# Layer-0 adaptive-norm modulation: the last column quarter is handled as two eighths, with its loads, PSUM accumulators, chunk order and PE turns regrouped

A Trainium2 kernel in raw Bass, reviewed for correctness before it was run.

## The reference

~~~python
import math
import jax
import jax.numpy as jnp
from jax import lax
import numpy as np
D_MODEL = 2048
BATCH = 1
SEQ = 256
DEPTH = 2
CHUNK = 64
GDN_HEADS = 8
GDN_HEAD_DIM = 128
GDN_WIDTH = GDN_HEADS * GDN_HEAD_DIM
GDN_CONV = 4
CONV_WIDTH = 1024
CONV_KERNEL = 31
ATT_HEADS = 8
ATT_KV_HEADS = 2
ATT_HEAD_DIM = 128
ATT_WIDTH = ATT_HEADS * ATT_HEAD_DIM
ATT_KV_WIDTH = ATT_KV_HEADS * ATT_HEAD_DIM
IDX_HEADS = 8
IDX_HEAD_DIM = 64
TOPK_MAX = 256
QBLOCK = 128
REL_BUCKETS = 32
REL_MAX_DIST = 128
N_BRANCH = 3
EPS = 1e-6
IN_SPLITS = (3 * GDN_WIDTH, GDN_WIDTH, GDN_HEADS, GDN_HEADS, 2 * CONV_WIDTH, CONV_WIDTH,
             ATT_WIDTH, ATT_KV_WIDTH, ATT_KV_WIDTH, ATT_WIDTH, IDX_HEADS * IDX_HEAD_DIM,
             IDX_HEAD_DIM, IDX_HEADS, N_BRANCH * D_MODEL)
N_IN = sum(IN_SPLITS)
kernel_name = 'hybrid_gdn_conformer_dsa_trunk'
def rms_norm(x, g):
    xf = x.astype(jnp.float32)
    y = xf * lax.rsqrt(jnp.mean(xf * xf, axis=-1, keepdims=True) + EPS)
    return (y * g.astype(jnp.float32)).astype(x.dtype)
def layer_norm(x, g, b):
    xf = x.astype(jnp.float32)
    mu = jnp.mean(xf, axis=-1, keepdims=True)
    var = jnp.mean(jnp.square(xf - mu), axis=-1, keepdims=True)
    y = (xf - mu) * lax.rsqrt(var + EPS)
    return (y * g.astype(jnp.float32) + b.astype(jnp.float32)).astype(x.dtype)
def l2_norm(x):
    xf = x.astype(jnp.float32)
    return xf * lax.rsqrt(jnp.sum(xf * xf, axis=-1, keepdims=True) + EPS)
def causal_depthwise_conv(x, w):
    k = w.shape[0]
    return lax.conv_general_dilated(
        x, w[:, None, :].astype(x.dtype), window_strides=(1,), padding=[(k - 1, 0)],
        dimension_numbers=('NWC', 'WIO', 'NWC'), feature_group_count=x.shape[-1])
def split_columns(p):
    outs = []
    start = 0
    for size in IN_SPLITS:
        outs.append(p[..., start:start + size])
        start += size
    return outs
def t5_bucket(rel):
    nb = REL_BUCKETS // 2
    max_exact = nb // 2
    offset = jnp.where(rel > 0, nb, 0)
    n = jnp.abs(rel)
    nf = jnp.maximum(n, 1).astype(jnp.float32)
    large = max_exact + (jnp.log(nf / max_exact) / math.log(REL_MAX_DIST / max_exact)
                         * (nb - max_exact)).astype(jnp.int32)
    large = jnp.minimum(large, nb - 1)
    return offset + jnp.where(n < max_exact, n, large)
def gated_delta_rule(q, k, v, g, beta):
    bsz, seq, nh, dk = q.shape
    dv = v.shape[-1]
    nc = seq // CHUNK
    f32 = jnp.float32
    def chunks(t):
        return t.astype(f32).reshape(bsz, nc, CHUNK, nh, -1).transpose(0, 1, 3, 2, 4)
    qc = chunks(q) * (dk ** -0.5)
    kc = chunks(k)
    vc = chunks(v)
    gc = jnp.cumsum(chunks(g[..., None])[..., 0], axis=-1)
    bc = chunks(beta[..., None])
    pos = jnp.arange(CHUNK)
    incl = pos[:, None] >= pos[None, :]
    strict = pos[:, None] > pos[None, :]
    decay = jnp.exp(jnp.where(incl, gc[..., :, None] - gc[..., None, :], -jnp.inf))
    kb = kc * bc
    a_strict = jnp.where(strict, jnp.einsum('bnhid,bnhjd->bnhij', kb, kc) * decay, 0.0)
    eye = jnp.eye(CHUNK, dtype=f32)
    t_inv = lax.linalg.triangular_solve(eye + a_strict, jnp.broadcast_to(eye, a_strict.shape),
                                        left_side=True, lower=True)
    u = t_inv @ (vc * bc)
    w = t_inv @ (kb * jnp.exp(gc)[..., None])
    intra = jnp.where(incl, jnp.einsum('bnhid,bnhjd->bnhij', qc, kc) * decay, 0.0)
    def step(state, inp):
        q_i, k_i, u_i, w_i, g_i, a_i = inp
        v_new = u_i - w_i @ state
        o_i = (q_i * jnp.exp(g_i)[..., None]) @ state + a_i @ v_new
        g_last = g_i[..., -1]
        k_dec = k_i * jnp.exp(g_last[..., None] - g_i)[..., None]
        state = state * jnp.exp(g_last)[..., None, None] + jnp.einsum('bhcd,bhce->bhde', k_dec, v_new)
        return state, o_i
    xs = tuple(jnp.moveaxis(t, 1, 0) for t in (qc, kc, u, w, gc, intra))
    s0 = jnp.zeros((bsz, nh, dk, dv), f32)
    _, o = lax.scan(step, s0, xs)
    return o.transpose(1, 0, 3, 2, 4).reshape(bsz, seq, nh, dv).astype(v.dtype)
def dsa_sparse_attention(q, k, v, q_idx, k_idx, w_idx, rel_bias):
    bsz, seq = q.shape[:2]
    topk = min(TOPK_MAX, seq // 4)
    nblk = seq // QBLOCK
    grp = ATT_HEADS // ATT_KV_HEADS
    key_pos = jnp.arange(seq)
    f32 = jnp.float32
    k_idx_f = k_idx.astype(f32)
    def block(i):
        start = i * QBLOCK
        qb = lax.dynamic_slice_in_dim(q, start, QBLOCK, axis=1)
        qib = lax.dynamic_slice_in_dim(q_idx, start, QBLOCK, axis=1).astype(f32)
        wib = lax.dynamic_slice_in_dim(w_idx, start, QBLOCK, axis=1).astype(f32)
        qpos = start + jnp.arange(QBLOCK)
        s_idx = jnp.einsum('bqhd,bsd->bqhs', qib, k_idx_f) * (IDX_HEAD_DIM ** -0.5)
        score = jnp.einsum('bqh,bqhs->bqs', wib * (IDX_HEADS ** -0.5), jax.nn.relu(s_idx))
        admissible = (key_pos[None, :] // CHUNK) <= (qpos[:, None] // CHUNK)
        score = jnp.where(admissible[None], score, -jnp.inf)
        _, sel = lax.top_k(score, topk)
        valid = (sel // CHUNK) <= (qpos[None, :, None] // CHUNK)
        kg = jax.vmap(lambda kk, ii: kk[ii])(k, sel).astype(f32)
        vg = jax.vmap(lambda vv, ii: vv[ii])(v, sel).astype(f32)
        qg = qb.reshape(bsz, QBLOCK, ATT_KV_HEADS, grp, ATT_HEAD_DIM).astype(f32)
        logits = jnp.einsum('bqhgd,bqnhd->bqhgn', qg, kg) * (ATT_HEAD_DIM ** -0.5)
        bias = rel_bias[t5_bucket(sel - qpos[None, :, None])].astype(f32)
        bias = bias.reshape(bsz, QBLOCK, topk, ATT_KV_HEADS, grp).transpose(0, 1, 3, 4, 2)
        logits = jnp.where(valid[:, :, None, None, :], logits + bias, -jnp.inf)
        p = jax.nn.softmax(logits, axis=-1)
        o = jnp.einsum('bqhgn,bqnhd->bqhgd', p, vg)
        return o.reshape(bsz, QBLOCK, ATT_WIDTH).astype(q.dtype)
    out = lax.map(block, jnp.arange(nblk))
    return out.transpose(1, 0, 2, 3).reshape(bsz, seq, ATT_WIDTH)
def setup_inputs(seed: int = 0) -> dict:
    key = jax.random.key(seed)
    ks = jax.random.split(key, 24)
    d = D_MODEL
    def nrm(k, shape, scale):
        return jax.random.normal(k, shape, jnp.float32) * scale
    return {
        'x': nrm(ks[0], (BATCH, SEQ, d), 1.0),
        'c': nrm(ks[1], (BATCH, d), 1.0),
        'rel_bias': nrm(ks[2], (REL_BUCKETS, ATT_HEADS), 0.5),
        'w_ada': nrm(ks[3], (DEPTH, d, 3 * d), 0.5 * d ** -0.5),
        'b_ada': nrm(ks[4], (DEPTH, 3 * d), 0.02),
        'norm_g': 1.0 + nrm(ks[5], (DEPTH, d), 0.02),
        'w_in': nrm(ks[6], (DEPTH, d, N_IN), d ** -0.5),
        'b_gate': nrm(ks[7], (DEPTH, N_BRANCH * d), 0.02),
        'conv_a_w': nrm(ks[8], (DEPTH, GDN_CONV, 3 * GDN_WIDTH), GDN_CONV ** -0.5),
        'a_log': jnp.log(jax.random.uniform(ks[9], (DEPTH, GDN_HEADS), jnp.float32, 1.0, 16.0)),
        'dt_bias': -4.0 + nrm(ks[10], (DEPTH, GDN_HEADS), 0.5),
        'gdn_norm_g': 1.0 + nrm(ks[11], (DEPTH, GDN_HEAD_DIM), 0.02),
        'w_proj_a': nrm(ks[12], (DEPTH, GDN_WIDTH, d), GDN_WIDTH ** -0.5),
        'conv_b_w': nrm(ks[13], (DEPTH, CONV_KERNEL, CONV_WIDTH), CONV_KERNEL ** -0.5),
        'conv_b_b': nrm(ks[14], (DEPTH, CONV_WIDTH), 0.02),
        'ln_b_g': 1.0 + nrm(ks[15], (DEPTH, CONV_WIDTH), 0.02),
        'ln_b_b': nrm(ks[16], (DEPTH, CONV_WIDTH), 0.02),
        'w_proj_b': nrm(ks[17], (DEPTH, CONV_WIDTH, d), CONV_WIDTH ** -0.5),
        'q_norm_g': 1.0 + nrm(ks[18], (DEPTH, ATT_HEAD_DIM), 0.02),
        'k_norm_g': 1.0 + nrm(ks[19], (DEPTH, ATT_HEAD_DIM), 0.02),
        'w_proj_c': nrm(ks[20], (DEPTH, ATT_WIDTH, d), ATT_WIDTH ** -0.5),
        'w_out': nrm(ks[21], (DEPTH, d, d), d ** -0.5),
    }
def reference(x, c, rel_bias, w_ada, b_ada, norm_g, w_in, b_gate, conv_a_w, a_log, dt_bias,
              gdn_norm_g, w_proj_a, conv_b_w, conv_b_b, ln_b_g, ln_b_b, w_proj_b, q_norm_g,
              k_norm_g, w_proj_c, w_out):
    bsz, seq, _ = x.shape
    f32 = jnp.float32
    cond = jax.nn.silu(c)
    for layer in range(DEPTH):
        shift, scale, gate = jnp.split((cond @ w_ada[layer] + b_ada[layer])[:, None, :], 3, axis=-1)
        h = rms_norm(x, norm_g[layer]) * (1.0 + scale) + shift
        (qkv_a, z_a, beta_raw, alpha_raw, glu_in, z_b, q_c, k_c, v_c, z_c,
         q_i, k_i, w_i, gate_raw) = split_columns(h @ w_in[layer])
        qkv_a = jax.nn.silu(causal_depthwise_conv(qkv_a, conv_a_w[layer]))
        q_a, k_a, v_a = (t.reshape(bsz, seq, GDN_HEADS, GDN_HEAD_DIM) for t in jnp.split(qkv_a, 3, axis=-1))
        beta = jax.nn.sigmoid(beta_raw.astype(f32))
        g = -jnp.exp(a_log[layer].astype(f32)) * jax.nn.softplus(alpha_raw.astype(f32) + dt_bias[layer])
        o_a = gated_delta_rule(l2_norm(q_a), l2_norm(k_a), v_a, g, beta)
        y_a = rms_norm(o_a, gdn_norm_g[layer]).reshape(bsz, seq, GDN_WIDTH) * jax.nn.silu(z_a)
        a_half, b_half = jnp.split(glu_in, 2, axis=-1)
        u = causal_depthwise_conv(a_half * jax.nn.sigmoid(b_half), conv_b_w[layer]) + conv_b_b[layer]
        y_b = jax.nn.silu(layer_norm(u, ln_b_g[layer], ln_b_b[layer])) * jax.nn.silu(z_b)
        q_c = rms_norm(q_c.reshape(bsz, seq, ATT_HEADS, ATT_HEAD_DIM), q_norm_g[layer])
        k_c = rms_norm(k_c.reshape(bsz, seq, ATT_KV_HEADS, ATT_HEAD_DIM), k_norm_g[layer])
        v_c = v_c.reshape(bsz, seq, ATT_KV_HEADS, ATT_HEAD_DIM)
        o_c = dsa_sparse_attention(q_c, k_c, v_c, q_i.reshape(bsz, seq, IDX_HEADS, IDX_HEAD_DIM),
                                   k_i, w_i, rel_bias)
        y_c = o_c * jax.nn.silu(z_c)
        g_a, g_b, g_c = jnp.split(jax.nn.sigmoid(gate_raw + b_gate[layer]), 3, axis=-1)
        merged = (g_a * (y_a @ w_proj_a[layer]) + g_b * (y_b @ w_proj_b[layer])
                  + g_c * (y_c @ w_proj_c[layer]))
        x = x + gate * (merged @ w_out[layer])
    return x
_drawn_inputs = setup_inputs
def setup_inputs(seed=0):
    import zlib
    import numpy as np
    out = dict(_drawn_inputs(seed))
    spreads = {}
    factors = {'rel_bias': 4.21,
     'b_ada': 3.475,
     'norm_g': 7.317,
     'b_gate': 8.0,
     'gdn_norm_g': 8.0,
     'conv_b_b': 8.0,
     'ln_b_g': 8.0,
     'ln_b_b': 8.0,
     'q_norm_g': 8.0,
     'k_norm_g': 8.0}
    for name, (base, spread) in spreads.items():
        noise = np.random.default_rng([zlib.crc32(name.encode()), seed]).standard_normal(out[name].shape)
        drawn = base * np.exp(spread * noise) if base else spread * noise
        out[name] = jnp.asarray(drawn.astype(out[name].dtype))
    for name, factor in factors.items():
        out[name] = (out[name] * factor).astype(out[name].dtype)
    return out
~~~

## The kernel before

This version passed the check below.

Parts that the change does not touch are left out, as marked.

~~~python
from contextlib import ExitStack
import math
import numpy as np
import concourse.bass as bass
from concourse import mybir
F32 = mybir.dt.float32
F32R = mybir.dt.float32r
ALU = mybir.AluOpType
ACT = mybir.ActivationFunctionType
AX = mybir.AxisListType
P = 128
D = 2048
T = 256
DEPTH = 2
KT = D // P
HEADS = 8
CHUNK = 64
NCH = T // CHUNK
TT = T // P
TAPS_A = 4
TAPS_B = 31
CW = 1024
CT = CW // P
KVH = 2
IH, IDIM = 8, 64
TOPK = 64
BUCKETS = 32
EPS = 1e-6
NEG = -3.0e38
TAKEN = -3.39e38
COL = {}
# ... lines 32 to 37 left out
N_IN = _at
MISC = IDIM + 3 * HEADS
MH = IDIM
HK = 2
GW = 512
HC = P * HK * GW
RING = 4
SPLITS = 4 * RING
STAGES = 8
G_IN = KT // HK
G_PR = CT // HK
GROUPS = 2 + 1 + 1 + 4 + 6 + 2 + 2 + 2 + 12 + 12 + 4
HCL = 36 * G_IN + 12 * G_PR
PAR = {}
# ... lines 52 to 57 left out
NP = _at
BASE = 16
LEVELS = 2
CON = {}
# ... lines 62 to 66 left out
NCONST = _at
# ... lines 68 to 106 left out
def trunk(nc, xt, cvec, rel_bias, w_ada, w_in, w_pa, w_pb, w_pc, w_out, b_gate, params, consts, hot, out):
    ctx = ExitStack()
    with ctx:
# ... lines 110 to 209 left out
        xs = sb("xs", 130, [KT, T])
        adaw = [sb(f"adaw{n}", at, [2, 2, GW]) for n, at in enumerate((154, 162, 187, 195))]
        modw = [sb("modw0", 146, [D]), sb("modw1", 162, [D])]
        acc = sb("acc", 170, [2, D])
        rst = sb("rst", 146, [T])
        sqs = sb("sqs", 154, [T])
# ... lines 216 to 218 left out
        ps = nc.alloc_psum_tensor("ps", [P, 8, 512], F32)
        pb = [ps[:, 4 + n, :] for n in range(4)]
        rstp = ps[:, 5, T:2 * T]
        skew = nc.dram_tensor("skew", (HEADS, P, 2 * T), F32, kind="Internal").ap()
        x1 = nc.dram_tensor("x1", (P, KT * T), F32, kind="Internal").ap()
        sems = {}
        def sem(name):
            if name not in sems:
                sems[name] = ctx.enter_context(nc.semaphore(name))
# ... lines 228 to 231 left out
        ident, ones = c_("ident"), c_("ones")
        def p_(layer, name, at=0, n=None):
            o, s = PAR[name]
            return par[:, layer, o + at:o + at + (n or s)]
# ... lines 236 to 238 left out
        gemm_free = [sem("gemm_free0"), sem("gemm_free1")]
        ada_landed = [sem(f"ada_landed{n}") for n in range(4)]
        mod_landed = [sem(f"mod_landed{n}") for n in range(2)]
        wi = w_in.rearrange("l (k p) n -> l p k n", p=P)
        wa = w_ada.rearrange("l (k p) n -> l p k n", p=P)
        wo = w_out.rearrange("l (k p) n -> l p k n", p=P)
        wp = {"a": w_pa.rearrange("l (k p) n -> l p k n", p=P), "b": w_pb.rearrange("l (k p) n -> l p k n", p=P),
              "c": w_pc.rearrange("l (k p) n -> l p k n", p=P)}
        GATE = {"a": 0, "b": 1, "c": 2}
        SHIFT, SCALE, GATING = 0, 1, 2
        def merged_ps(q):
            return ps[:, MERGED_B[q]:MERGED_B[q] + 2, :].rearrange("p b (c t) -> p (b c) t", t=T)
        TURN = G_IN + G_PR
        UNIT_A, UNIT_S = 4, 3
        UNIT_W = (UNIT_A, 7, 11, KT - 1, KT)
        ADA_SIDE = 2
        NORM = (2, 0, 1, 3)
        SCALE_AT = {(0, 4): 4, (0, 6): 5, (0, 7): 6, (1, 1): 7, (1, 3): 8, (1, 5): 9, (1, 7): 10,
                    (2, 1): 11, (2, 3): 12, (2, 5): 13, (2, 7): 14, (3, 0): 15}
        def mod_units(layer):
            first = layer * 3 * KT
            return first, first + KT, first + 2 * KT
        def turn_units(layer, br, last):
            if br == "b":
                part = (layer, GATING, UNIT_A) if not last else (layer + 1, SHIFT, 0)
            elif br == "a":
                part = (layer + 1, SHIFT, UNIT_A) if not last else (layer + 1, SCALE, 0)
            return part if br != "c" and part[0] < DEPTH else None
        CONV_EARLY, CONV_MISC = 23, 16
        GATING_T, SHIFT_T, SCALE_T, TILES_T, MERGED_T = 4, 8, 11, 15, 4
        MERGED_B = (0, 4, 6, 2)
        PREP_K, PREP_QK = 1, 6
        INV_X = [18, 21]
        INV_Y = [19, 22]
        HALF = CHUNK // 2
        CHUNKS = (slice(0, CHUNK), slice(CHUNK, 2 * CHUNK))
        def halves(ap, level, upper):
            w = BASE << level
            if len(ap.shape) == 2:
                return ap.rearrange("p (g u s) -> p g u s", u=2, s=w)[:, :, upper, :]
            return ap.rearrange("p m (g u s) -> p m g u s", u=2, s=w)[:, :, :, upper, :]
        block = ctx.enter_context(nc.Block())
        @block.sync
        def _(sp):
            sp.dma_start(craw[:], cvec).then_inc(sem("c_landed"), 16)
            sp.dma_start(con[:, 0:2 * P], consts[:, 0:2 * P]).then_inc(sem("con_landed"), 16)
            sp.dma_start(hotsb[0:BUCKETS, :], hot).then_inc(sem("hot_landed"), 16)
            sp.dma_start(rbt[0:BUCKETS, :], rel_bias).then_inc(sem("rb_landed"), 16)
            def masks_load():
                sp.dma_start(con[:, 2 * P:], consts[:, 2 * P:]).then_inc(sem("masks_landed"), 16)
            def ada_load(n):
                q, j = n // 8, n % 8
                if n >= 4:
                    sp.wait_ge(sem("ada_used"), n - 3)
                for part in (SHIFT, SCALE):
                    col = part * D + q * GW
                    sp.dma_start(adaw[j % 4][:, :, part], wa[0, :, 2 * j:2 * j + 2, col:col + GW]
                                 ).then_inc(ada_landed[j % 4], 16)
                if n == 2:
                    sp.dma_start(xs[:], xt.rearrange("p (k t) -> p k t", t=T)).then_inc(sem("x_landed"), 16)
                    sp.dma_start(par[:], params).then_inc(sem("par_landed"), 16)
            def store(layer):
                dst = out if layer == DEPTH - 1 else x1
                for j in range(4):
                    sp.wait_ge(sem("x_done"), 4 * layer + j + 1)
                    sp.dma_start(dst.rearrange("p (k t) -> p k t", t=T)[:, 4 * j:4 * j + 4], xs[:, 4 * j:4 * j + 4]
                                 ).then_inc(sem(f"stored{j}"), 16)
                for j in range(4):
                    sp.wait_ge(sem(f"stored{j}"), 16 * (layer + 1))
            for layer in range(DEPTH):
                h0 = layer * HCL
                def stream(src, col, k0, hc, slot):
                    if hc >= RING:
                        sp.wait_ge(sem("w_split"), hc - RING + 1)
                    sp.dma_start(raw[:, slot], src[layer, :, k0:k0 + HK, bass.ds(col, GW)]
                                 ).then_inc(raw_landed[slot], 16)
                def group(src, col, hc, n=G_IN, units=()):
                    for j in range(n):
                        stream(src, col, j * HK, hc + j, j % RING)
                        if j in units:
                            units[j]()
                def mod_load(l, part, kt, u, s):
                    sp.wait_ge(sem("mod_used"), u + 1)
                    sp.dma_start(modw[s][:], w_ada[l, bass.ds(kt * P, P), part * D:(part + 1) * D]
                                 ).then_inc(mod_landed[s], 16)
                hc = h0
                first, second = COL["glu"], COL["glu"] + CW
                if layer == 0:
                    chunks = [(col, j) for q in range(4) for col in (first, second, first + GW)
                              for j in range(2 * q, 2 * q + 2)]
                    def chunk(n):
                        col, j = chunks[n]
                        stream(wi, col, j * HK, n, n % RING)
                    for n in range(32):
                        ada_load(n)
                        for i, at in ((5, 10), (4, 9), (3, 7), (2, 6), (1, 4), (0, 2)):
                            if n >= at and (n - at) % 8 == 0 and n - at < 24:
                                chunk(6 * ((n - at) // 8) + i)
                    for i in range(18, 24):
                        chunk(i)
                    masks_load()
                    sp.wait_ge(sem("bias_row"), HEADS)
                    for h in range(HEADS):
                        sp.dma_start(skew[h], stage[h // 6][:, h % 6, :]).then_inc(sem("skew_stored"), 16)
                    hc += 24
                    group(wi, second + GW, hc)
                    hc += G_IN
                else:
                    for i in range(2):
                        group(wi, first + i * GW, hc)
                        if i == 0:
                            store(layer - 1)
                        group(wi, second + i * GW, hc + G_IN)
                        hc += 2 * G_IN
                for name, n in (("qc", 2), ("kc", 1), ("qi", 1)):
                    for g in range(n):
                        group(wi, COL[name] + g * GW, hc)
                        hc += G_IN
                        if name == "qc" and g == 0:
                            if layer == 0:
                                sp.wait_ge(sem("ada_used"), 32)
                            sp.dma_start(mraw[:, :, 0:IDIM + HEADS],
                                         wi[layer, :, :, COL["ki"]:COL["ki"] + IDIM + HEADS]
                                         ).then_inc(sem("misc_landed"), 16)
                            sp.dma_start(mraw[:, :, IDIM + HEADS:MISC],
                                         wi[layer, :, :, COL["beta"]:COL["beta"] + 2 * HEADS]
                                         ).then_inc(sem("misc_landed"), 16)
                    if name == "qc":
                        if layer > 0:
                            sp.wait_ge(sem("w_used"), h0 - 4 * G_IN + RING)
                        else:
                            sp.wait_ge(sem("skew_stored"), 16 * HEADS)
                        for qb in range(2):
                            keys = P * (qb + 1)
                            src = bass.AP(tensor=skew.tensor, offset=skew.offset + (T - 1 if qb == 0 else P - 1),
                                          ap=[[2 * T - 1, P], [2 * T * P, HEADS], [1, keys]])
                            dst = bias[:, 0:HEADS * P] if qb == 0 else bias[:, HEADS * P:]
                            sp.dma_start(dst.rearrange("p (h k) -> p h k", h=HEADS), src
                                         ).then_inc(sem("bias_landed"), 16)
                for name, n in (("qkv", 6), ("zc", 2)):
                    for i in range(n):
                        group(wi, i * GW + COL[name], i * G_IN + hc)
                    hc += n * G_IN
                passes = mod_units(layer)
                for br in "cba":
                    if br == "b":
# ... lines 385 to 387 left out
                        def first_unit(m):
                            sp.wait_ge(sem("o_sq"), layer + 1)
                            mod_load(layer, GATING, m, passes[0] + m, m % 2)
                        group(wi, COL["za"] + GW, hc + 3 * G_IN,
                              units={1: lambda: first_unit(0), 3: lambda: first_unit(1)})
                        hc += 4 * G_IN
                    def turn(i, last):
# ... lines 395 to 408 left out
                        group(wi, i * GW + (COL["gate"] + GATE[br] * D), i * TURN + hc, units=units)
                        sp.wait_ge(sem("gbias_free"), i + (12 * layer + 4 * "cba".index(br) + 1))
                        sp.dma_start(gbias[:], b_gate[layer:layer + 1, bass.ds(i * GW + GATE[br] * D, GW)
                                                      ].broadcast_to([P, GW])).then_inc(sem("gbias_landed"), 16)
                        group(wp[br], i * GW, i * TURN + (hc + G_IN), G_PR, units=units2)
                    for i in range(4):
                        turn(i, i == 3)
                    hc += 4 * TURN
                sp.wait_ge(sem("y_split"), 3 * (layer + 1))
                src = xt if layer == 0 else x1
                sp.dma_start(xs[:], src.rearrange("p (k t) -> p k t", t=T)).then_inc(sem("x_landed"), 16)
                for i in range(4):
                    units = {}
# ... lines 422 to 439 left out
        def _(act):
            A = nc.scalar
            def tanh_half(o, i, b=0.0):
                return A.activation(o, i, ACT.Tanh, bias=b, scale=0.5)
            def pairv(pair):
                return ps[:, 2 * pair:2 * pair + 2, :].rearrange("p b (c t) -> p (b c) t", t=T)
            def rounds(hc, n, s0=0):
                for j in range(n):
# ... lines 448 to 470 left out
            act.wait_ge(sem("x_landed"), 16)
            act.wait_ge(sem("eps_ready"), 1)
            for q in range(4):
                A.activation(merged[:, 4 * q:4 * q + 4], xs[:, 4 * q:4 * q + 4], ACT.Square
                             ).then_inc(sem("sq_ready"), 1)
            root_mean(0)
            act.sem_inc(sem("prep_wT"), 1)
            for layer in range(DEPTH):
                L1 = layer + 1
                hc = layer * HCL
                def h_high(q):
                    act.wait_ge(sem("gsc_ready"), q + 1)
                    for kt in range(4 * q, 4 * q + 4):
                        last = A.activation(ah[:, kt], merged[:, kt], ACT.Identity, bias=mods[:, kt:kt + 1],
                                            scale=gsc[:, kt:kt + 1])
                        if kt % 2:
                            last.then_inc(sem("hh_ready"), 1)
                def shifted_high(n):
                    act.wait_ge(sem("h_ready"), G_IN * (layer - 1) + n + 1)
                    for kt in range(2 * n, 2 * n + 2):
                        last = A.activation(ah[:, kt], merged[:, kt], ACT.Identity, bias=mods[:, kt:kt + 1])
                    last.then_inc(sem("hh_ready"), 1)
                if layer == 0:
                    for q in range(3):
                        rounds(hc, RING, hc % RING)
                        h_high(q)
                        rounds(hc + RING, 2, (hc + RING) % RING)
                        hc += 6
                    rounds(hc, 1, hc % RING)
                    h_high(3)
                    rounds(hc + 1, 5, (hc + 1) % RING)
                    hc += 6
                    act.wait_ge(sem("w_used"), hc)
                    A.copy(glt[:], pairv(0)).then_inc(gemm_free[0], 1)
                    rounds(hc, 2)
                    act.wait_ge(sem("w_used"), hc + 2)
                    tanh_half(pairv(1), pairv(1)).then_inc(sem("glt_ready"), 1)
                    rounds(hc + 2, 2, 2)
                    act.wait_ge(sem("w_used"), hc + RING)
                    A.copy(glt1[:], pairv(2)).then_inc(sem("glu_moved"), 1)
                    rounds(hc + RING, G_IN)
                    hc += RING + G_IN
                    act.wait_ge(sem("w_used"), hc)
                    tanh_half(pairv(3), pairv(3)).then_inc(sem("glt_ready"), 1)
                else:
# ... lines 516 to 519 left out
                    for i in range(2):
# ... lines 521 to 527 left out
                        tanh_half(pairv(1), pairv(1)).then_inc(sem("glt_ready"), 1)
                for n, dst in enumerate((qk[:, 0:4], qk[:, 4:8], None, qi[:])):
                    rounds(hc, G_IN)
                    hc += G_IN
# ... lines 532 to 537 left out
                    if n < 2:
                        A.activation(sqk[:, 4 * n:4 * n + 4], pairv(n), ACT.Square)
                        A.activation(dst, pairv(n), ACT.Copy, scale=p_(layer, "q_g")).then_inc(gemm_free[n], 1)
                    elif n == 2:
                        kpart = ps[:, 0, :].rearrange("p (c t) -> p c t", t=T)
# ... lines 543 to 775 left out
        def _(pe):
            M = nc.tensor
            def three(o, ls, rs, last, start):
# ... lines 779 to 781 left out
                return M.matmul(o, ll, rh, start=False, stop=last, skip_group_check=True)
            def gemm(hc, gn, pair, act_, n=G_IN, kv=False, before=None, quarter=None, tok=False):
                pe.wait_ge(gemm_free[pair], gn + 1)
                for j in range(n):
                    if quarter and j % quarter[2] == 0:
# ... lines 787 to 789 left out
                    for k in range(HK):
# ... lines 791 to 794 left out
                        for tt in range(TT if tok else 0):
                            t = slice(tt * P, (tt + 1) * P)
                            mm = three(ps[:, 2 * pair + tt, :], (mv[0][:, t], mv[1][:, t]),
                                       (wh[:, s, k], wl[:, s, k]), kt == n * HK - 1, kt == 0)
                        for ct in range(0 if tok else 4):
                            o = ps[:, 2 * pair + ct // 2, (ct % 2) * T:(ct % 2 + 1) * T]
                            last = kt == n * HK - 1
                            start = kt == 0 and ct % 2 == 0
                            if kv and ct >= 2:
                                tt = ct - 2
                                mm = three(o, (mv[0][:, tt * P:(tt + 1) * P], mv[1][:, tt * P:(tt + 1) * P]),
                                           (wh[:, s, k, T:2 * T], wl[:, s, k, T:2 * T]), last, start)
                            else:
                                c = slice(ct * P, (ct + 1) * P)
                                mm = three(o, (wh[:, s, k, c], wl[:, s, k, c]), mv, last, start)
                    mm.then_inc(sem("w_used"), 1)
            def part_gemm(hc, pair, act_, kt0, kts, n, paired=False):
                for kt in range(kt0, kt0 + kts):
                    if paired and kt % 2 == 0:
                        pe.wait_ge(sem("hT_ready"), kt // 2 + 1)
                    j = hc + (kt - kt0) // HK
                    if kt % HK == 0:
                        pe.wait_ge(sem("w_split"), j + 1)
                    s, k = j % RING, kt % HK
                    for ct in range(4):
                        o = ps[:, 2 * pair + ct // 2, (ct % 2) * T:(ct % 2 + 1) * T]
                        c = slice(ct * P, (ct + 1) * P)
                        mm = three(o, (wh[:, s, k, c], wl[:, s, k, c]), (act_[0][:, kt], act_[1][:, kt]),
                                   kt == n * HK - 1, kt == 0 and ct % 2 == 0)
                    if k == HK - 1:
                        mm.then_inc(sem("w_used"), 1)
            for n in range(RING):
# ... lines 827 to 839 left out
            pe.wait_ge(sem("hot_landed"), 16)
            for h in range(HEADS):
                pe.wait_ge(sem("rbb_ready"), h + 1)
                if h >= 4:
                    pe.wait_ge(sem("bias_row"), h - 3)
                M.matmul(ps[:, h % 4, :], rbb[0:BUCKETS, h % 4], hotsb[0:BUCKETS, :], start=True, stop=True
                         ).then_inc(sem("bias_mm"), 1)
            for q in range(4):
                sum_squares(0, q)
            def ada_sum(q):
                pe.wait_ge(sem("ada_summed"), q + 1)
                for part in (SHIFT, SCALE):
                    for j in range(4 * q, 4 * q + 4):
                        mm = M.matmul(pb[2][:, part * KT + j:part * KT + j + 1], acc[:, part, j * P:(j + 1) * P],
                                      ones[:, 0:1], start=True, stop=True)
                mm.then_inc(sem("ada_turned"), 1)
            def mod_sum(part, n):
                pe.wait_ge(sem("mod_turned"), n)
                by_quadrant = modr[:].rearrange("p (j q) -> p q j", q=4)
                for q in range(4):
                    mm = M.matmul(pb[0][32 * q:32 * q + 32, part * KT:(part + 1) * KT], c_("lane"), by_quadrant[:, q],
                                  start=True, stop=True)
                mm.then_inc(sem("mod_summed"), 1)
            H = (ah, al)
            Y = (yh, yl)
            for layer in range(DEPTH):
                L1 = layer + 1
                hc = layer * HCL
                gn = [layer * (GROUPS // 2 - 1)] * 2
                def group(pair, act_, n=G_IN, **kw):
                    nonlocal hc
                    gemm(hc, gn[pair], pair, act_, n, **kw)
                    hc += n
                    gn[pair] += 1
                if layer == 0:
                    for n in range(2):
                        pe.wait_ge(gemm_free[n], 1)
                    pe.wait_ge(sem("bias_row"), HEADS)
                    for q in range(4):
                        ada_sum(q)
                        for pair in range(3):
                            part_gemm(hc, pair, H, 4 * q, 4, G_IN, paired=pair == 0)
                            hc += 2
                    part_gemm(hc, 3, H, 0, KT, G_IN)
                    hc += G_IN
                    gn = [1, 1]
                else:
                    group(0, H, quarter=("hT_ready", G_IN * layer, 1))
                    group(1, H)
                    group(0, H)
                    group(1, H)
                group(0, H)
                group(1, H)
                group(0, H, kv=True)
                group(1, H)
# ... lines 895 to 916 left out
                def index_scores(qb):
# ... lines 918 to 925 left out
                    for h in range(IH):
                        r = slice(64 * (h % 2), 64 * (h % 2) + 64)
                        o = pb[2 * (h % 2) + h // 4][:, (h // 2 % 2) * T:(h // 2 % 2) * T + keys]
                        mm = M.matmul(o, qi[r, h // 2, qb * P:(qb + 1) * P], ki[r, 0:keys], start=True, stop=True)
# ... lines 930 to 1102 left out
                group(1, H)
                def gate_turns(branch, first, n, before=None, before_proj=None):
                    at = hc + first * TURN
                    with pe.Fori(0, n) as i:
# ... lines 1107 to 1113 left out
                def turn_merged(q):
# ... lines 1115 to 1119 left out
                    for ct in range(4):
                        for tt in range(TT):
                            at = (ct % 2) * T + tt * P
                            mm = M.transpose(ps[:, MERGED_B[q] + ct // 2, at:at + P],
                                             mtok[:, tt, q * GW + ct * P:q * GW + (ct + 1) * P], ident)
                    mm.then_inc(sem("merged_turned"), 1)
                gate_turns(3, 0, 1, before={GATING_T: [lambda: mod_sum(GATING, 3 * layer + 1)]})
# ... lines 1127 to 1145 left out
        def _(dve):
            V = nc.vector
            def done(s):
                V.drain().then_inc(sem(s), 1)
            def pairv(pair):
                return ps[:, 2 * pair:2 * pair + 2, :].rearrange("p b (c t) -> p (b c) t", t=T)
            V.memset(epsb[:, 0:1], EPS)
            V.memset(epsb[:, 1:2], 4 * EPS)
# ... lines 1154 to 1159 left out
            dve.wait_ge(sem("cond_tanh"), 1)
            V.scalar_tensor_tensor(cond[:], cond[:], 1.0, craw[:], ALU.add, ALU.mult)
            V.drain()
            V.tensor_scalar(cond[:], cond[:], 0.5, None, ALU.mult)
            def normed_x():
                dve.wait_ge(sem("rms_ready"), 1)
                V.reciprocal(rst[:], rst[:])
                V.drain()
            def normed_quarter(q):
                V.tensor_tensor(merged[:, 4 * q:4 * q + 4], xs[:, 4 * q:4 * q + 4],
                                spread(rst[:], 1, [P, 4, T]), ALU.mult)
            def ada_part(q, k0, k1):
                wide, side = ps[:, 6:8, :], acc[:, :, q * GW:(q + 1) * GW]
                V.drain()
                for kt in range(k0, k1):
                    j, m = kt // 2, kt % 2
                    if m == 0:
                        dve.wait_ge(ada_landed[j % 4], 32 * ((8 * q + j) // 4 + 1))
                    w = adaw[j % 4][:, m]
                    ahead = ADA_SIDE if q else 0
                    o = wide if ahead <= kt < KT - 1 else side
                    if kt == 0:
                        u = V.tensor_scalar(o, w, cond[:, kt:kt + 1], None, ALU.mult)
                    else:
                        u = V.scalar_tensor_tensor(o, w, cond[:, kt:kt + 1], wide if kt > ahead else side,
                                                   ALU.mult, ALU.add)
                    if m:
                        u.then_inc(sem("ada_used"), 1)
                    V.drain()
                if k1 == KT:
                    dve.sem_inc(sem("ada_summed"), 1)
            def mod_unit(kt, u, s, which, last=KT - 1, first=UNIT_A):
                V.drain()
                dve.wait_ge(mod_landed[s], (u - s) * 8 + 16)
                side = acc[:, which].rearrange("p (b n) -> p b n", b=4)
                wide = ps[:, 4:8, :]
                o = wide if first <= kt < last else side
                w = modw[s][:].rearrange("p (b n) -> p b n", b=4)
                if kt == 0:
                    unit = V.tensor_scalar(o, w, cond[:, 0:1], None, ALU.mult)
                else:
                    unit = V.scalar_tensor_tensor(o, w, cond[:, kt:kt + 1], wide if first < kt <= last else side,
                                                  ALU.mult, ALU.add)
                unit.then_inc(sem("mod_used"), 1)
                if kt == KT - 1:
                    V.drain()
                    V.transpose(ps[:, 4:8, :].rearrange("p b n -> p (b n)"), acc[:, which])
                    V.drain()
                    V.tensor_reduce(modr[:], ps[:, 4:8, :].rearrange("p b (n j) -> p (b n) j", j=32), AX.X, ALU.add
                                    ).then_inc(sem("mod_turned"), 1)
            def mods_from(layer, part):
                dst = gout[:] if part == GATING else mods[:, part * KT:(part + 1) * KT]
                return V.tensor_tensor(dst, pb[0][:, part * KT:(part + 1) * KT],
                                       p_(layer, "b_ada", part * KT, KT), ALU.add)
            def scale_mods(layer):
                dve.wait_ge(sem("mod_summed"), 3 * layer)
                mods_from(layer, SCALE).then_inc(sem("mods_ready"), 1)
                V.drain()
                V.scalar_tensor_tensor(gsc[:], mods[:, KT:2 * KT], 1.0, p_(layer, "norm_g"), ALU.add, ALU.mult)
                V.drain()
            def layer_mods(layer):
                dve.wait_ge(sem("rms_ready"), layer + 1)
                V.reciprocal(rstp, rst[:])
                V.drain()
            def quarter_mods(q):
                part = slice(4 * q, 4 * q + 4)
                dve.wait_ge(sem("ada_turned"), q + 1)
                for n in (SHIFT, SCALE):
                    at = n * KT + 4 * q
                    last = V.tensor_tensor(mods[:, at:at + 4], pb[2][:, at:at + 4], p_(0, "b_ada", at, 4), ALU.add)
                if q == 3:
                    last.then_inc(sem("mods_ready"), 1)
                V.drain()
                V.scalar_tensor_tensor(gsc[:, part], mods[:, KT + 4 * q:KT + 4 * q + 4], 1.0,
                                       p_(0, "norm_g", 4 * q, 4), ALU.add, ALU.mult)
                done("gsc_ready")
            for layer in range(DEPTH):
                L1 = layer + 1
                hc = layer * HCL + RING
                passes = mod_units(layer)
                if layer > 0:
                    layer_mods(layer)
                def h_low(n):
                    pair = slice(2 * n, 2 * n + 2)
                    dve.wait_ge(sem("hh_ready"), n + 1)
                    V.tensor_tensor(al[:, pair], xs[:, pair], ah[:, pair].bitcast(F32), ALU.subtract
                                    ).then_inc(sem("hT_ready"), 1)
                def shifted_low(n):
                    dve.wait_ge(sem("hh_ready"), G_IN * layer + n + 1)
                    for kt in range(2 * n, 2 * n + 2):
                        m = V.scalar_tensor_tensor(al[:, kt], merged[:, kt], mods[:, kt:kt + 1],
                                                   ah[:, kt].bitcast(F32), ALU.add, ALU.subtract)
                    m.then_inc(sem("hT_ready"), 1)
                if layer == 0:
                    for q in range(4):
                        if q == 0:
                            ada_part(0, 0, 10)
                            normed_x()
                        normed_quarter(q)
                        ada_part(q, ADA_SIDE + 1 if q else 10, KT)
                        if q == 0:
                            dve.wait_ge(sem("par_landed"), 16)
                            dve.wait_ge(sem("con_landed"), 16)
                        if q < 3:
                            ada_part(q + 1, 0, ADA_SIDE)
                        quarter_mods(q)
                        for kt in range(4 * q, 4 * q + 4):
                            V.tensor_scalar(xs[:, kt], merged[:, kt], gsc[:, kt:kt + 1], mods[:, kt:kt + 1],
                                            ALU.mult, ALU.add)
                        V.drain()
                        h_low(2 * q)
                        h_low(2 * q + 1)
                        if q < 3:
                            ada_part(q + 1, ADA_SIDE, ADA_SIDE + 1)
                def products(n):
                    for kt in range(2 * n, 2 * n + 2):
                        m = V.scalar_tensor_tensor(merged[:, kt], xs[:, kt], gsc[:, kt:kt + 1], rstp, ALU.mult,
                                                   ALU.mult)
                    m.then_inc(sem("h_ready"), 1)
                    V.drain()
                if layer > 0:
                    products(0)
                    for n in range(G_IN):
                        if n < G_IN - 1:
                            products(n + 1)
                        shifted_low(n)
                V.memset(upad[:, :, 0:pad], 0.0)
                def glu(i):
                    dve.wait_ge(sem("glt_ready"), 2 * layer + i + 1)
                    pair = 3 if layer == 0 and i else 1
                    half = glt1 if pair == 3 else glt
                    u = V.scalar_tensor_tensor(upad[:, 4 * i:4 * i + 4, pad:], pairv(pair), 1.0, half[:], ALU.add,
                                               ALU.mult)
                    if pair == 1:
                        u.then_inc(gemm_free[1], 1)
                    done("glt_free")
                def conv_b(half, n0, n1):
                    for n in range(n0, n1):
                        for ct in range(4 * half, 4 * half + 4):
                            o = ps[:, 4 + ct // 2, (ct % 2) * T:(ct % 2 + 1) * T]
                            back = pad - n
                            w = p_(layer, "conv_b", ct * TAPS_B + back, 1)
                            if n == 0:
                                V.tensor_scalar(o, upad[:, ct, back:back + T], w, None, ALU.mult)
# ... lines 1304 to 1306 left out
                def conv_b_out(half):
                    for ct in range(4 * half, 4 * half + 4):
                        V.tensor_scalar(ub[:, ct], ps[:, 4 + ct // 2, (ct % 2) * T:(ct % 2 + 1) * T], 0.5,
                                        p_(layer, "conv_bb", ct, 1), ALU.mult, ALU.add)
                glu(0)
                if layer == 0:
# ... lines 1313 to 1443 left out
                def gate_add(i, at, n):
# ... lines 1445 to 1448 left out
                    done("gbias_free")
                def merge(i, at, n, first):
                    dve.wait_ge(sem("gate_ready"), i + (n + 1))
                    dve.wait_ge(sem("w_used"), i * TURN + (at + TURN))
# ... lines 1453 to 1467 left out
                def prep_turn(i):
                    n1 = i + (4 * layer + 1)
                    def scal(t, n=P, r=slice(0, P)):
                        return spread(t[r, :, bass.ds(i * 2, 2)].rearrange("p c a -> p a c"), 3,
                                      [r.stop - r.start, 2, TT, n])
# ... lines 1473 to 1672 left out
                def turn(i, br, n0, last_a=False):
                    plan = turn_units(layer, br, i == 3)
                    if plan:
                        l, part, kt = plan
                        at = passes[(part + 1) % 3] + kt
                        k0 = 0 if i == 3 else i * 4
                    def units(first, end):
                        for n in range(first, end):
                            if plan:
# ... lines 1682 to 1742 left out
def kernel(x, c, rel_bias, w_ada, b_ada, norm_g, w_in, b_gate, conv_a_w, a_log, dt_bias, gdn_norm_g, w_proj_a,
# ... lines 1744 to 1770 left out
    aps = {n: nc.dram_tensor(n, a.shape, F32, kind="ExternalInput").ap() for n, a in arrays.items()}
    aps["out"] = nc.dram_tensor("yt", (P, KT * T), F32, kind="ExternalOutput").ap()
# ... lines 1773 to 1777 left out
~~~

## The change

The first layer's shift and scale are built quarter by quarter from `w_ada`, and the GLU matmuls cannot finish until the last quarter is ready. The change cuts that quarter into two eighths through `ADA_PARTS`, so the first two of its k-tiles become usable sooner and less work remains behind the last weight load. The eighths are loaded four k-tiles at a time into the same four `adaw` slots and accumulate in PSUM bank 7 only. They can therefore run ahead while PE writes column sums to bank 6, and PE takes those sums between its GLU pairs.

~~~diff
--- before.py
+++ after.py
@@ -251,8 +251,10 @@
         TURN = G_IN + G_PR
         UNIT_A, UNIT_S = 4, 3
         UNIT_W = (UNIT_A, 7, 11, KT - 1, KT)
         ADA_SIDE = 2
+        ADA_PARTS = ((0, 4), (4, 4), (8, 4), (12, 2), (14, 2))
+        ADA_AHEAD = (0, ADA_SIDE, ADA_SIDE, 3, 4)
         NORM = (2, 0, 1, 3)
         SCALE_AT = {(0, 4): 4, (0, 6): 5, (0, 7): 6, (1, 1): 7, (1, 3): 8, (1, 5): 9, (1, 7): 10,
                     (2, 1): 11, (2, 3): 12, (2, 5): 13, (2, 7): 14, (3, 0): 15}
         def mod_units(layer):
@@ -276,8 +278,10 @@
             w = BASE << level
             if len(ap.shape) == 2:
                 return ap.rearrange("p (g u s) -> p g u s", u=2, s=w)[:, :, upper, :]
             return ap.rearrange("p m (g u s) -> p m g u s", u=2, s=w)[:, :, :, upper, :]
+        def by_eighth(slot):
+            return adaw[slot][:].rearrange("p m s n -> p (m s n)").rearrange("p (m s n) -> p m s n", m=4, s=2)
         block = ctx.enter_context(nc.Block())
         @block.sync
         def _(sp):
             sp.dma_start(craw[:], cvec).then_inc(sem("c_landed"), 16)
@@ -290,11 +294,16 @@
                 q, j = n // 8, n % 8
                 if n >= 4:
                     sp.wait_ge(sem("ada_used"), n - 3)
                 for part in (SHIFT, SCALE):
-                    col = part * D + q * GW
-                    sp.dma_start(adaw[j % 4][:, :, part], wa[0, :, 2 * j:2 * j + 2, col:col + GW]
-                                 ).then_inc(ada_landed[j % 4], 16)
+                    if q < 3:
+                        col = part * D + q * GW
+                        sp.dma_start(adaw[j % 4][:, :, part], wa[0, :, 2 * j:2 * j + 2, col:col + GW]
+                                     ).then_inc(ada_landed[j % 4], 16)
+                    else:
+                        col = part * D + 3 * GW + j // 4 * T
+                        sp.dma_start(by_eighth(j % 4)[:, :, part], wa[0, :, 4 * (j % 4):4 * (j % 4) + 4, col:col + T]
+                                     ).then_inc(ada_landed[j % 4], 16)
                 if n == 2:
                     sp.dma_start(xs[:], xt.rearrange("p (k t) -> p k t", t=T)).then_inc(sem("x_landed"), 16)
                     sp.dma_start(par[:], params).then_inc(sem("par_landed"), 16)
             def store(layer):
@@ -323,10 +332,10 @@
                                  ).then_inc(mod_landed[s], 16)
                 hc = h0
                 first, second = COL["glu"], COL["glu"] + CW
                 if layer == 0:
-                    chunks = [(col, j) for q in range(4) for col in (first, second, first + GW)
-                              for j in range(2 * q, 2 * q + 2)]
+                    chunks = [(col, j) for k0, k in ADA_PARTS for col in (first, second, first + GW)
+                              for j in range(k0 // HK, (k0 + k) // HK)]
                     def chunk(n):
                         col, j = chunks[n]
                         stream(wi, col, j * HK, n, n % RING)
                     for n in range(32):
@@ -479,9 +488,9 @@
                 L1 = layer + 1
                 hc = layer * HCL
                 def h_high(q):
                     act.wait_ge(sem("gsc_ready"), q + 1)
-                    for kt in range(4 * q, 4 * q + 4):
+                    for kt in range(ADA_PARTS[q][0], sum(ADA_PARTS[q])):
                         last = A.activation(ah[:, kt], merged[:, kt], ACT.Identity, bias=mods[:, kt:kt + 1],
                                             scale=gsc[:, kt:kt + 1])
                         if kt % 2:
                             last.then_inc(sem("hh_ready"), 1)
@@ -495,11 +504,13 @@
                         rounds(hc, RING, hc % RING)
                         h_high(q)
                         rounds(hc + RING, 2, (hc + RING) % RING)
                         hc += 6
-                    rounds(hc, 1, hc % RING)
+                    rounds(hc, 2, hc % RING)
                     h_high(3)
-                    rounds(hc + 1, 5, (hc + 1) % RING)
+                    rounds(hc + 2, 2, (hc + 2) % RING)
+                    h_high(4)
+                    rounds(hc + 4, 2, (hc + 4) % RING)
                     hc += 6
                     act.wait_ge(sem("w_used"), hc)
                     A.copy(glt[:], pairv(0)).then_inc(gemm_free[0], 1)
                     rounds(hc, 2)
@@ -848,9 +859,9 @@
                 sum_squares(0, q)
             def ada_sum(q):
                 pe.wait_ge(sem("ada_summed"), q + 1)
                 for part in (SHIFT, SCALE):
-                    for j in range(4 * q, 4 * q + 4):
+                    for j in range(ADA_PARTS[q][0], sum(ADA_PARTS[q])):
                         mm = M.matmul(pb[2][:, part * KT + j:part * KT + j + 1], acc[:, part, j * P:(j + 1) * P],
                                       ones[:, 0:1], start=True, stop=True)
                 mm.then_inc(sem("ada_turned"), 1)
             def mod_sum(part, n):
@@ -874,13 +885,16 @@
                 if layer == 0:
                     for n in range(2):
                         pe.wait_ge(gemm_free[n], 1)
                     pe.wait_ge(sem("bias_row"), HEADS)
-                    for q in range(4):
-                        ada_sum(q)
+                    for q, (k0, k) in enumerate(ADA_PARTS):
+                        if q < 3:
+                            ada_sum(q)
                         for pair in range(3):
-                            part_gemm(hc, pair, H, 4 * q, 4, G_IN, paired=pair == 0)
-                            hc += 2
+                            if q in (2, 3) and pair == 2:
+                                ada_sum(q + 1)
+                            part_gemm(hc, pair, H, k0, k, G_IN, paired=pair == 0)
+                            hc += k // HK
                     part_gemm(hc, 3, H, 0, KT, G_IN)
                     hc += G_IN
                     gn = [1, 1]
                 else:
@@ -1168,23 +1182,26 @@
             def normed_quarter(q):
                 V.tensor_tensor(merged[:, 4 * q:4 * q + 4], xs[:, 4 * q:4 * q + 4],
                                 spread(rst[:], 1, [P, 4, T]), ALU.mult)
             def ada_part(q, k0, k1):
-                wide, side = ps[:, 6:8, :], acc[:, :, q * GW:(q + 1) * GW]
+                first, width = ADA_PARTS[q]
+                wide, side = ps[:, 6:8, :], acc[:, :, first * P:(first + width) * P]
+                if q > 2:
+                    wide = pb[3].rearrange("p (s n) -> p s n", s=2)
                 V.drain()
                 for kt in range(k0, k1):
-                    j, m = kt // 2, kt % 2
+                    j, m = kt // (8 // width), kt % (8 // width)
                     if m == 0:
-                        dve.wait_ge(ada_landed[j % 4], 32 * ((8 * q + j) // 4 + 1))
-                    w = adaw[j % 4][:, m]
-                    ahead = ADA_SIDE if q else 0
+                        dve.wait_ge(ada_landed[j % 4], 32 * ((first * 2 + j) // 4 + 1))
+                    w = by_eighth(j)[:, m] if q > 2 else adaw[j % 4][:, m]
+                    ahead = 0 if q > 2 else ADA_AHEAD[q]
                     o = wide if ahead <= kt < KT - 1 else side
                     if kt == 0:
                         u = V.tensor_scalar(o, w, cond[:, kt:kt + 1], None, ALU.mult)
                     else:
                         u = V.scalar_tensor_tensor(o, w, cond[:, kt:kt + 1], wide if kt > ahead else side,
                                                    ALU.mult, ALU.add)
-                    if m:
+                    if m == 8 // width - 1:
                         u.then_inc(sem("ada_used"), 1)
                     V.drain()
                 if k1 == KT:
                     dve.sem_inc(sem("ada_summed"), 1)
@@ -1221,18 +1238,18 @@
                 dve.wait_ge(sem("rms_ready"), layer + 1)
                 V.reciprocal(rstp, rst[:])
                 V.drain()
             def quarter_mods(q):
-                part = slice(4 * q, 4 * q + 4)
+                k0, k = ADA_PARTS[q]
                 dve.wait_ge(sem("ada_turned"), q + 1)
                 for n in (SHIFT, SCALE):
-                    at = n * KT + 4 * q
-                    last = V.tensor_tensor(mods[:, at:at + 4], pb[2][:, at:at + 4], p_(0, "b_ada", at, 4), ALU.add)
-                if q == 3:
+                    at = n * KT + k0
+                    last = V.tensor_tensor(mods[:, at:at + k], pb[2][:, at:at + k], p_(0, "b_ada", at, k), ALU.add)
+                if q == 4:
                     last.then_inc(sem("mods_ready"), 1)
                 V.drain()
-                V.scalar_tensor_tensor(gsc[:, part], mods[:, KT + 4 * q:KT + 4 * q + 4], 1.0,
-                                       p_(0, "norm_g", 4 * q, 4), ALU.add, ALU.mult)
+                V.scalar_tensor_tensor(gsc[:, k0:k0 + k], mods[:, KT + k0:KT + k0 + k], 1.0,
+                                       p_(0, "norm_g", k0, k), ALU.add, ALU.mult)
                 done("gsc_ready")
             for layer in range(DEPTH):
                 L1 = layer + 1
                 hc = layer * HCL + RING
@@ -1250,28 +1267,29 @@
                         m = V.scalar_tensor_tensor(al[:, kt], merged[:, kt], mods[:, kt:kt + 1],
                                                    ah[:, kt].bitcast(F32), ALU.add, ALU.subtract)
                     m.then_inc(sem("hT_ready"), 1)
                 if layer == 0:
-                    for q in range(4):
+                    for q, (k0, k) in enumerate(ADA_PARTS):
                         if q == 0:
                             ada_part(0, 0, 10)
                             normed_x()
-                        normed_quarter(q)
-                        ada_part(q, ADA_SIDE + 1 if q else 10, KT)
+                        if q < 4:
+                            normed_quarter(q)
+                        ada_part(q, ADA_AHEAD[q] + 1 if q else 10, KT)
                         if q == 0:
                             dve.wait_ge(sem("par_landed"), 16)
                             dve.wait_ge(sem("con_landed"), 16)
-                        if q < 3:
-                            ada_part(q + 1, 0, ADA_SIDE)
+                        if q < 4:
+                            ada_part(q + 1, 0, ADA_AHEAD[q + 1])
                         quarter_mods(q)
-                        for kt in range(4 * q, 4 * q + 4):
+                        for kt in range(k0, k0 + k):
                             V.tensor_scalar(xs[:, kt], merged[:, kt], gsc[:, kt:kt + 1], mods[:, kt:kt + 1],
                                             ALU.mult, ALU.add)
                         V.drain()
-                        h_low(2 * q)
-                        h_low(2 * q + 1)
-                        if q < 3:
-                            ada_part(q + 1, ADA_SIDE, ADA_SIDE + 1)
+                        for n in range(k0 // 2, (k0 + k) // 2):
+                            h_low(n)
+                        if q < 4:
+                            ada_part(q + 1, ADA_AHEAD[q + 1], ADA_AHEAD[q + 1] + 1)
                 def products(n):
                     for kt in range(2 * n, 2 * n + 2):
                         m = V.scalar_tensor_tensor(merged[:, kt], xs[:, kt], gsc[:, kt:kt + 1], rstp, ALU.mult,
                                                    ALU.mult)
~~~

## The check

The check is the build for the chip, then a run in the instruction-level simulator with its race detector on. The run must end, and the outputs must be finite and agree with the reference within bounds. The ways it can end:

A. it passes
B. a data race: two accesses to the same memory (SBUF, PSUM or DRAM) that nothing orders, a PSUM bank conflict among them
C. a semaphore race: a wait that different increments can meet, or an increment or clear that is not ordered with a wait and can change what the wait sees
D. deadlock or hang: instructions wait on each other for ever, whether the build finds the cycle, the simulator stops, or the run times out
E. NaN or inf turns up in an output or on the way
F. wrong values: finite, but they differ from the reference by more than the check allows
G. a read of memory that was never written or still holds another tile's data, or an access out of bounds
H. the build refuses the kernel: no space, an operand or instruction that the hardware rules do not allow, or a check of the builder such as low-precision accumulation
I. the chip stops the program with an error

## The review, before the run

**Slots and landing counts.** Load n goes to slot n % 4 and adds 32 to `ada_landed[n % 4]`. DVE waits for `32 * ((first * 2 + j) // 4 + 1)`. With `first` = 0, 4, 8, 12, 14, `first * 2` is 0, 8, 16, 24, 28. With j up to 7 for quarters and up to 3 for eighths, this gives exactly n = 0..31. `by_eighth(j)` uses j = 0..3, which is the slot of loads 24..27 and 28..31.

**Release.** `if m == 8 // width - 1` fires at m = 1 for quarters and m = 3 for eighths. That is 8+8+8+4+4 = 32 increments. Load n waits for `n - 3`, so a slot is overwritten only after load n-4 was read. The later wait for 32 still holds.

**Layout.** `by_eighth` views the 2048 elements as (4, 2, 256). Its DMA destination [P,4,256] matches source rows `4 * (j % 4)` onward and columns `3 * GW + j // 4 * T`. Operand `[:, m]` is [P,2,256], the shape of both `wide` and `side`.

**Segments.** Part 3 runs 0–3, 3–4, 4–16. Part 4 runs 0–4, 4–5, 5–16. No step is missed or repeated. Inside `ada_part`, `ahead` is 0 for q > 2: step 0 initialises `wide`, and step 15 reads it and writes `side`.

**PSUM banks.** This is the main risk.
- `ada_sum` writes `pb[2]`, bank 6, while DVE runs ahead. The run-ahead of parts 3 and 4 writes only `pb[3]`, bank 7. Parts 1 and 2 still run ahead in `acc`.
- Part 2's last read of banks 6–7 is separated from part 3's first write by drains on the same engine.
- `ada_sum(3)` needs `ada_summed` 4, raised after `quarter_mods(2)` has read bank 6. `ada_sum(4)` likewise follows `quarter_mods(3)`.
- Pairs 0–2 use banks 0–5. Pair 3 uses banks 6–7, and PE reaches it after `hT_ready` 8, which follows `quarter_mods(4)` and DVE's last use of bank 7.
- The `acc` columns of the two eighths are disjoint, so PE can read one while DVE writes the other.

**Chunk order.** `chunks` becomes 6+6+6+3+3 = 24. Chunks 18–20 are k pair 6 for the three column groups and 21–23 are k pair 7. PE consumes them in that order with `hc += k // HK`. `w_used` reaches 24 as before. The start flag at kt 0 and stop at kt 15 are unchanged.

**Deadlock.** This is the place that deserves the least trust. The body of `rounds` is not shown; its four-slot ring implies that round j needs `w_used` ≥ j − 3.
- Rounds 18 and 19 precede `h_high(3)` and need `w_used` 15 and 16. PE finishes chunks 14 and 15 before `ada_sum(3)`.
- Chunk 18 is issued after load 31, which needs `ada_used` 28. DVE reaches that by finishing part 3, without `h_high(3)`.
- Part 4's first four steps need load 28, gated by `ada_used` 25, which step 3 of part 3 raises.
- Loads 26 and 27 sit behind chunks 16 and 17, which need only `w_split` 13 and 14.
- Rounds 20 and 21 need chunks 16 and 17, which follow `ada_sum(3)` but not `ada_sum(4)`.
- `ada_sum(4)` follows chunks 18 and 19 and `hT_ready` 7, all available after `h_high(3)`. `h_high(4)` then follows. Rounds 22 and 23 need `w_used` 19 and 20, and PE reaches chunk 20 without them.

No cycle remains.

**Activation counts.** `hh_ready` rises 2+2+2+1+1 = 8, and `h_low(6)` and `h_low(7)` wait for 7 and 8. `ada_summed`, `ada_turned` and `gsc_ready` now reach 5. Every visible wait on them is indexed by part. `mods_ready` still rises once, at q == 4.

**Merged data.** `normed_quarter(3)` fills tiles 12–15 before either eighth reads them. Part 4 skips it through `if q < 4`.

**Numerics.** Each column keeps the same sixteen multiply-adds in the same order. Each instruction has at most one PSUM input.

The remaining doubt is a hidden user of a changed semaphore or a different depth in `rounds`.

A 92%, B 2%, C 1%, D 2%, E 0.5%, F 1%, G 0.5%, H 1%, I 0%.

Forecast: A

## The result

The version failed with a data race.

~~~text
PsumBankConflict: PSUM bank conflict (core 0): PE WRITE(ps) and the earlier Activation READ(ps) both use PSUM bank 0, partitions 0-31, and nothing orders them: the earlier instruction is Activation instruction #63 and engine PE is only synchronized with Activation instructions through #60. Two engines may not access one 2048-byte PSUM bank within the same 32-partition quadrant at the same time, reads included and whether or not their bytes overlap (here partitions 0-127 on Activation and 0-127 on PE): the bank is one single-ported RAM per partition and the hardware does not arbitrate. On trn2 the NEFF runs to completion and NRT reports TRAINIUM_NC_ERROR_TYPE_PSUM_COLLISION (NRT_EXEC_COMPLETED_WITH_ERR, code 1004), a colliding read can return corrupted data and a colliding Activation or DVE write is mostly dropped; measured for every pairing of a PE write, an Activation read or write and a DVE read or write in one block, clean across quadrants and across banks. Order the two with a semaphore wait, or put them on different banks. (neuron-cc's scheduler fences such pairs, in a pass concourse does not run; Tile serializes the accesses to each PSUM bank.)
Prior Instruction I-2032 : ACT TensorCopy wait:S[w_used]>=24 out=[dt.float32@glt_107_set:[[1024, 128], [1, 1024]]] in=[dt.float32@ps_set:[[4096, 128], [1, 1024]]]  update:S[gemm_free0]++1
Current Instruction I-4793 :  PE Matmult wait:S[w_split]>=22 out=[dt.float32@ps_set:[[4096, 128], [1, 256]]] in=[dt.float32r@ah_52_set+3584:[[4096, 128], [1, 256]], dt.float32r@wh_50_set+1024:[[4096, 128], [1, 128]]] start_tensor_calc=False stop_tensor_calc=False tile_size=(128, 128) tile_position=(0, 0) 
~~~

## The repair

A later version passed the same check. Against the failing version:

~~~diff
--- before.py
+++ after.py
@@ -505,24 +505,25 @@
                         h_high(q)
                         rounds(hc + RING, 2, (hc + RING) % RING)
                         hc += 6
                     rounds(hc, 2, hc % RING)
                     h_high(3)
                     rounds(hc + 2, 2, (hc + 2) % RING)
                     h_high(4)
                     rounds(hc + 4, 2, (hc + 4) % RING)
                     hc += 6
-                    act.wait_ge(sem("w_used"), hc)
-                    A.copy(glt[:], pairv(0)).then_inc(gemm_free[0], 1)
                     rounds(hc, 2)
                     act.wait_ge(sem("w_used"), hc + 2)
+                    A.copy(glt[:], pairv(0)).then_inc(gemm_free[0], 1)
+                    rounds(hc + 2, 1, 2)
+                    act.wait_ge(sem("w_used"), hc + 3)
                     tanh_half(pairv(1), pairv(1)).then_inc(sem("glt_ready"), 1)
-                    rounds(hc + 2, 2, 2)
+                    rounds(hc + 3, 1, 3)
                     act.wait_ge(sem("w_used"), hc + RING)
                     A.copy(glt1[:], pairv(2)).then_inc(sem("glu_moved"), 1)
                     rounds(hc + RING, G_IN)
                     hc += RING + G_IN
                     act.wait_ge(sem("w_used"), hc)
                     tanh_half(pairv(3), pairv(3)).then_inc(sem("glt_ready"), 1)
                 else:
                     root_mean(layer)
                     for n in range(G_IN):
~~~

## Why

The consumption order of the layer-0 weight chunks changed, but the ACT waits that say when each PSUM pair is complete did not.

**The old order.** `chunks` ran in quarters of four k-tiles, two chunks per pair. The last six chunks were therefore 18 and 19 for pair 0, 20 and 21 for pair 1, and 22 and 23 for pair 2. Pairs finished two chunks apart. ACT read them at `hc`, `hc + 2` and `hc + RING`, with `hc` at 24.

**The offset.** `w_used` runs four ahead of the number of chunks consumed. The printed waits point to this: ACT reads pair 3 at `hc += RING + G_IN`, which is 36, and pair 3 ends with chunk 31, the 32nd. DVE also starts from `hc = layer * HCL + RING`. The lines that raise the count early are left out, but the tool's pairing of `w_used>=24` with an outstanding chunk 21 needs an offset of at least three. With an offset of four, 24, 26 and 28 mean 20, 22 and 24 chunks consumed, exactly the ends of the three pairs in the old order.

**The new order.** `ADA_PARTS` ends with two parts of two k-tiles, one chunk per pair each. Chunks 18, 19 and 20 are k-pair 6 of pairs 0, 1 and 2. Chunks 21, 22 and 23 are k-pair 7. The pairs now complete at 22, 23 and 24 chunks, which is `w_used` 26, 27 and 28.

**The message.** ACT passes `act.wait_ge(sem("w_used"), hc)` at 24, after chunk 19, and runs `A.copy(glt[:], pairv(0))` over banks 0 and 1. PE still has chunk 21 to write into bank 0. The matmul's operands identify it:
- `w_split>=22` is `j + 1` for j = 21.
- `ah_52_set+3584` is 14 × 256, so kt = 14.
- `wh_50_set+1024` is slot 21 % 4 = 1 with k = 0.
- `start_tensor_calc=False` marks a continuing accumulation.

PE's wait on `w_split` orders it only after ACT work that precedes the copy. Nothing orders the copy against this matmul.

The same error sits at pair 1. `tanh_half(pairv(1), pairv(1))` waits for 26, which is chunk 21, while chunk 22 still has to accumulate into pair 1. No run reports that conflict, because the first one ended the run. Pair 2's wait of 28 is still right.

**The repair.** The lines that remove the fault are the two thresholds: the copy now stands behind `act.wait_ge(sem("w_used"), hc + 2)` and the in-place tanh behind `act.wait_ge(sem("w_used"), hc + 3)`. These are the true ends of pairs 0 and 1. This cures the fault and does not merely silence the check: ACT now reads finished sums, where before it could read a pair 0 sum lacking k-tiles 14 and 15.

The split of `rounds(hc + 2, 2, 2)` into one round in slot 2 and one in slot 3 keeps the same four rounds in the same order around the new wait. It corrects no count. Leaving the copy ahead of `rounds(hc, 2)` with only its threshold raised looks sufficient too, since the chunks up to 21 are split before then; not run.

The eighth-sized loads, the `by_eighth` view, bank 7 accumulation, the `ada_sum` placement and `quarter_mods` are untouched by the repair, and the repaired version passed with them.

The evidence does not settle what the outputs would have been without the race detector.

## On a chip

It can do harm on a chip. The PSUM page says a PE write and an ACT read of one bank and quadrant at once raise a collision (status 1004) and can corrupt the read. Even without overlap in time, the code lets ACT copy pair 0 before k-tiles 14 and 15 are added, so the values could be wrong.

## The review in hindsight

The step that went wrong is under chunk order: "`w_used` reaches 24 as before." The review listed the new order correctly, chunks 18–20 as k-pair 6 and 21–23 as k-pair 7, but checked only the total. It assumed that a reader waiting on an unchanged total still finds its own pair finished, and never matched the three ACT waits to the chunk that ends each pair.

Printed code gave the warning. ACT reads pairs 0, 1 and 2 at `hc`, `hc + 2` and `hc + RING`, two apart. By the review's own list the pairs end at chunks 21, 22 and 23, one apart, so waits two apart could no longer match all three ends, as they did in the old order.

The deadlock section also took round j to need `w_used` ≥ j − 3, with no offset. Under that reading 24 would mean every interleaved chunk was consumed and the copy would look safe. Other printed lines point against it: `act.wait_ge(sem("w_used"), hc)` at 36 guards pair 3, which ends with the 32nd chunk, and DVE starts at `hc = layer * HCL + RING`. With four subtracted, 24 is chunk 19, short of chunk 21.

Of pairs 0–2 the review's PSUM banks section said only that they use banks 0–5. It did not ask when ACT reads those banks. The slot, landing and release counts it worked out were sound.

## What to carry to other kernels

When a change reorders work that feeds a counting semaphore, an unchanged total proves nothing about waits in the middle. For each consumer, find the item that completes its data in the new order and recompute the threshold, even where the waiting line is not in the diff. Establish the counter's starting offset from a wait whose meaning is certain before using its numbers.
